# A change to a kernel

A Trainium2 kernel in raw Bass. Each change is traced through the code before it is run; then its result is given, and at the end why.

## The inputs

From the reference program:

~~~python
D_MODEL = 2048
BATCH = 1
SEQ = 512
DEPTH = 1
DEC_BATCH = 8
DEC_SEQ = 8
PAST_LEN = 4096
PAGE_SIZE = 128
D_PLE = 256
NORM_EPS = 1e-6
M_WIDTH = D_MODEL // 2
M_HEADS = 4
M_DH = M_WIDTH // M_HEADS
M_CONV = 4
M_CHUNK = 64
A_WIDTH = D_MODEL - M_WIDTH
A_HEADS = 16
A_DH = A_WIDTH // A_HEADS
A_KV = 4
A_GROUP = A_HEADS // A_KV
CMP_STRIDE = 16
CMP_LEN = 2 * CMP_STRIDE
CMP_HID = 64
SLC_BLK = 64
SLC_TOPN = 16
WINDOW = 512
Q_BLOCK = 128
KV_WIDTH = 6 * A_KV * A_DH
IN_SIZES = (M_WIDTH, M_WIDTH, M_WIDTH, M_HEADS, M_HEADS, A_WIDTH, KV_WIDTH, 3 * A_HEADS, A_WIDTH)
D_IN = sum(IN_SIZES)
SPLIT_AT = tuple(int(v) for v in np.cumsum(IN_SIZES)[:-1])
kernel_name = "hymba_mlstm_nsa_decoder_step"
~~~

The reference program's inputs, by name, type and shape:

~~~text
x_prompt: float32 [1, 512, 2048]
x_sample: float32 [8, 8, 2048]
cache_nsa_kv: float32 [1, 320, 128, 4, 4, 64]
cache_win_kv: float32 [1, 8, 512, 2, 4, 64]
state_mlstm_C: float32 [1, 8, 4, 256, 256]
state_mlstm_n: float32 [1, 8, 4, 256]
state_mlstm_m: float32 [1, 8, 4]
state_mlstm_conv: float32 [1, 8, 3, 1024]
page_table: int32 [8, 32]
p_prompt: float32 [1, 1, 512, 256]
p_sample: float32 [1, 8, 8, 256]
norm_w: float32 [1, 2048]
w_in: float32 [1, 2048, 6712]
m_conv_w: float32 [1, 4, 1024]
m_conv_b: float32 [1, 1024]
m_wq: float32 [1, 4, 256, 256]
m_wk: float32 [1, 4, 256, 256]
m_wv: float32 [1, 4, 256, 256]
m_b_i: float32 [1, 4]
m_b_f: float32 [1, 4]
m_norm_w: float32 [1, 4, 256]
a_q_norm: float32 [1, 64]
a_k_norm: float32 [1, 3, 64]
cmp_pe: float32 [1, 2, 32, 64]
cmp_w1: float32 [1, 2, 32, 64, 64]
cmp_w2: float32 [1, 2, 64, 64]
w_out: float32 [1, 2048, 2048]
ple_proj: float32 [1, 256, 2048]
ple_norm: float32 [1, 2048]
ple_gate: float32 [1, 2048, 2048]
~~~

## The kernel

This version passes the check below. Parts that the changes do not touch are left out, as marked.

~~~python
from contextlib import ExitStack
import numpy as np
import concourse.bass as bass
from concourse import mybir
F32 = mybir.dt.float32
F32R = mybir.dt.float32r
I32 = mybir.dt.int32
BF16 = mybir.dt.bfloat16
ALU = mybir.AluOpType
ACT = mybir.ActivationFunctionType
AX = mybir.AxisListType.X
P = 128
# ... lines 13 to 15 left out
NB = 8
# ... lines 17 to 22 left out
PAGE = 128
# ... lines 24 to 27 left out
AH, AD, KV = 16, 64, 4
GRP = AH // KV
AW = 1024
SEG, CLEN = 16, 32
BLK, TOPN = 64, 16
WIN = 512
CH = 512
# ... lines 35 to 46 left out
UP = 8
UC = UP * PAGE // SEG * KV
# ... lines 49 to 76 left out
ITEMS = ([("cmp", n) for n in range(4)] + [("key", n) for n in range(4)] + [("q", n) for n in range(8)]
         + [("val", n) for n in range(4)] + [(kind, n) for kind in ("u", "o", "z", "az") for n in range(8)] + [("gate", 0)])
NI = len(ITEMS)
# ... lines 80 to 82 left out
def nth(kinds, j):
    return sum(1 for kind, _ in ITEMS[:j + 1] if kind in kinds)
def project_in(nc, B, a, o):
    HALF, HK, RING = T // 2, KD // 2, 3
    STORED = ("cmp", "key", "val", "u", "az")
    halved = lambda ap: ap.rearrange("p (x t) -> p x t", x=2)
    with Semaphores(nc) as sem, ExitStack() as ctx:
        sb = lambda n, s, d=F32: ctx.enter_context(nc.sbuf_tensor(n, s, d, side="right"))
        ps = lambda n, s: ctx.enter_context(nc.psum_tensor(n, s, F32))
# ... lines 92 to 105 left out
        mm = ps("mm", [P, 3, 2, CH])
        aux = ps("aux", [P, 2, CH])
# ... lines 108 to 123 left out
        def _(sp):
            def load(m):
                if m >= 2 * NI:
# ... lines 127 to 164 left out
            for s in range(NI + 2):
# ... lines 166 to 171 left out
            for h in range(2):
                sp.wait_ge(wlo_done, 2 * NI)
                sp.dma_start(B.head_w[:, h], a["m_w"][h]).then_inc(B.head_w_in[h], 16)
            sp.dma_start(B.cpe[:], a["cmp_pe"]).then_inc(B.cw_in, 16)
            for i in range(3):
                sp.wait_ge(kv_out[i], 16 * sum(1 for j in range(NI) if ITEMS[j][0] in STORED and j % 3 == i))
            sp.wait_ge(row_out, 32 * nth(("o", "z"), NI - 1))
        @block.tensor
        def _(pe):
# ... lines 181 to 209 left out
            for s in range(NI + 1):
                if s < NI:
                    for h in range(2):
                        m = 2 * s + h
                        pe.wait_ge(whi_done, m + 1)
                        pe.wait_ge(wlo_done, m + 1)
                        if h == 0 and s >= 3:
                            pe.wait_ge(evac, s - 2)
                        for kk in range(HK):
                            k = h * HK + kk
                            if s == 0:
                                pe.wait_ge(xhi_done, k + 1)
                                pe.wait_ge(xlo_done, k + 1)
                            for i, (w, f) in enumerate(((whi, xhi), (whi, xlo), (wlo, xhi))):
                                for y in range(2):
                                    last = nc.tensor.matmul(mm[:, s % 3, y, 0:HALF], w[:, m % RING, kk, :], f[:, k, y * HALF:(y + 1) * HALF],
                                                            start=k == 0 and i == 0, stop=k == KD - 1 and i == 2)
                        last.then_inc(half_done, 1)
                if s == 1:
                    pe.wait_ge(ones_ready, 1)
                    pe.wait_ge(added, KD - 1)
                    for y in range(2):
                        last = nc.tensor.matmul(aux[:, y, 0:HALF], B.ones[:], rk[:, y * HALF:(y + 1) * HALF], start=True, stop=True)
# ... lines 233 to 238 stand in the diff
            step = Chain(act, act_step)
            small = [(B.plenw, a["ple_norm"]), (B.convw, a["conv_w"]), (B.convb, a["conv_b"]), (B.qnw, a["a_q_norm"]),
                     (B.knwc, a["k_norm_cols"]), (B.knw, a["a_k_norm"].partition_broadcast(P)), (B.cw2, a["cmp_w2"]), (B.bif, a["b_if"]),
                     (B.m0, a["m0"]), (B.ptab, a["page_table"]), (hist, a["conv_state"])]
            act.dma_start(B.normw[:], a["norm_w"]).then_inc(norm_in, 16)
            s_.preload_act_table_set("natural_log_exp_and_others")
            for dst, src in small:
                act.dma_start(dst[:], src).then_inc(small_in, 16)
            def high(m):
                if m >= 2 * NI:
                    return
                act.wait_ge(w_in[m % RING], 16 * (m // RING + 1))
                if m >= RING:
                    act.wait_ge(half_done, m - RING + 1)
                s_.activation(whi[:, m % RING], raw[:, m % RING], ACT.Copy).then_inc(whi_done, 1)
            def first(j):
                kind, n = ITEMS[j]
                src = stg[:, j % 3, :]
                if kind == "cmp":
# ... lines 258 to 329 left out
            for s in range(1, NI + 2):
# ... lines 331 to 333 left out
                if s <= NI:
                    first(s - 1)
                high(2 * s + 3)
        @block.vector
        def _(dve):
            v = nc.vector
            step = Chain(dve, dve_step)
            def low(m):
                if m >= 2 * NI:
# ... lines 343 to 422 left out
            def first(j):
# ... lines 424 to 427 left out
            v.memset(B.ones[:], 1.0).then_inc(ones_ready, 1)
# ... lines 429 to 468 left out
            for s in range(1, NI + 2):
                if s >= 2:
                    low(2 * s + 2)
                if s <= NI:
# ... lines 473 to 475 left out
                if s <= NI:
                    first(s - 1)
                low(2 * s + 3)
        @block.gpsimd
        def _(pool):
# ... lines 481 to 501 left out
def mlstm_units():
    first = lambda h: [("q", h, 0), ("q", h, 1), ("k", h, 0), ("k", h, 1)]
# ... lines 504 to 506 left out
    units = values(0) + first(0) + stacked(0) + turned(0)
    for h in range(MH):
        cs = [("cs", h, i) for i in range(2 * NB)]
        units += [("I", h, 0)]
        if h + 1 < MH:
            for j, u in enumerate(first(h + 1)):
# ... lines 513 to 523 left out
def mlstm_heads(nc, B, a, o):
# ... lines 525 to 529 left out
    with Semaphores(nc) as sem, ExitStack() as ctx:
        sb = lambda n, s, d=F32, side=None: ctx.enter_context(nc.sbuf_tensor(n, s, d, side=side))
        ps = lambda n, s: ctx.enter_context(nc.psum_tensor(n, s, F32))
# ... lines 533 to 559 left out
        pj = ps("m_pj", [P, RING, CH])
        st = ps("m_st", [P, 2, CH])
        nm = ps("m_nm", [P, 2, CH])
        ht = ps("m_ht", [P, 2, 2, P])
        pcol, pb = ht[:].rearrange("p x y c -> p (x y c)")[:, 0:80].rearrange("p (t w h) -> p t w h", t=5, w=4), st
        pbias, ph = st[:, 0, 0:4].rearrange("p (c x) -> p c x", c=2), st[:, 1, 0:2 * P].rearrange("p (c n) -> p c n", c=2)
        pk, pv = st[0:32, 0, 2 * P:4 * P], st[:, 1, 2 * P:4 * P]
        pt = st[:, 0, P:P + 64].rearrange("p (x n) -> p x n", x=2)
        halves = sb("cp_bias_halves", [P, 2])
        NC = NCMP_P
        first, second = B.cmpin[:, 0, 0:P], B.cmpin[:, 0, P:2 * P]
# ... lines 571 to 576 left out
        four = lambda r: r.rearrange("p (b t) -> p b t", t=TS).unsqueeze(2).to_broadcast([r.shape[0], NB, 4, TS])
# ... lines 578 to 597 left out
        def _(sp):
# ... lines 599 to 649 left out
        def _(pe):
            mm, tp = nc.tensor.matmul, nc.tensor.transpose
            def bank(u):
# ... lines 653 to 660 left out
            def keys_queries(h, behind):
                pe.wait_ge(w_in[h % 2], 16 * (h // 2 + 1))
                pe.wait_ge(ch_in[h % 2], 16 * (h // 2 + 1))
                for i, kind in enumerate(("q", "k")):
                    for dt in range(2):
                        out = bank((kind, h, dt))
                        for kt in range(2):
                            last = mm(out, w[:, h % 2, i, kt, dt * P:(dt + 1) * P], ch[:, h % 2, kt, 0:TP], start=kt == 0, stop=kt == 1)
                        last.then_inc(pj_done, 1)
                        if behind:
                            memories(h - 1, range(4 * (2 * i + dt), 4 * (2 * i + dt) + 4))
                            if h >= 2 and 2 * i + dt < 3:
                                features(h - 2, 2 * i + dt)
                if h >= 1:
                    pe.wait_ge(hv_ready, 5 * h - 5)
                for i in range(2):
                    for dt in range(2):
                        c0 = (2 * i + dt) * TSA
                        for kt in range(2):
                            last = mm(nm[:, 0, c0:c0 + TSA], w[:, h % 2, i, kt, dt * P:(dt + 1) * P], ch[:, h % 2, kt, TP:T],
                                      start=kt == 0, stop=kt == 1)
                last.then_inc(qs_done, 1)
# ... lines 683 to 688 stand in the diff
                    last.then_inc(pj_done, 1)
                pe.wait_ge(khq_ready, h + 1)
                for x in range(2):
                    out = bank(("ta", h, x))
                    for dt in range(2):
                        last = tp(out[:, dt * P:(dt + 1) * P], khq[:, dt, x * P:(x + 1) * P], B.ident[:])
                    last.then_inc(pj_done, 1)
            def values(h):
                for t, (t0, n) in enumerate(TILES):
                    out = bank(("v", h, t))
                    if t == 4:
                        pe.wait_ge(us_ready, h + 1)
                    for kt in range(2):
                        x = B.upad[:, 2 * h + kt, CONV - 1 + t0:CONV - 1 + t0 + n] if t < 4 else us[:, kt, :]
                        last = mm(out[0:n, 0:MD], x, w[:, h % 2, 2, kt, :], start=kt == 0, stop=kt == 1)
                    last.then_inc(pj_done, 1)
            def values_stacked(h):
                for x in range(2):
                    out = bank(("va", h, x))
                    for kt in range(2):
# ... lines 709 to 717 left out
            def scores(h):
                pe.wait_ge(qs_read, h + 1)
                for i in range(5):
# ... lines 721 to 725 left out
                    for kt in range(2):
                        if i < 4:
                            last = mm(st[:, s % 2, 0:TP - i * P], kh[:, kt, i * P:(i + 1) * P], qh[:, kt, i * P:TP],
                                      start=kt == 0, stop=kt == 1)
                        else:
                            last = mm(st[0:TSA, s % 2, 0:TSA], kh[:, kt, TP:T], qh[:, kt, TP:T], start=kt == 0, stop=kt == 1)
                    last.then_inc(st_done, 1)
            def from_state(h):
                out = bank(("I", h, 0))
# ... lines 735 to 743 left out
            def numerators(h):
                pe.wait_ge(ones_ready, 1)
                pe.wait_ge(pj_act, by_act["v", h, 4])
                for j in range(5):
# ... lines 748 to 753 left out
                    if j < 4:
                        for i in range(j + 1):
                            last = mm(nm[:, s % 2, 0:MD1], wgt[:, WCOL[i] + (j - i) * P:WCOL[i] + (j - i + 1) * P], vh[:, i, :], start=i == 0, stop=i == j)
                    else:
                        last = mm(nm[0:TSA, s % 2, 0:MD1], wgts[:], vh[0:TSA, 4, :], start=True, stop=True)
# ... lines 759 to 761 left out
            def memories(h, which):
                for i in which:
# ... lines 764 to 767 left out
                    mm(bank(("cs", h, i))[:, 0:MD2], ks[rows, x, dt * P:(dt + 1) * P], vs[rows, x, :],
                       start=True, stop=True).then_inc(pj_done, 1)
            def prompt_memory(h):
                for dt in range(2):
                    out = bank(("cp", h, dt))
# ... lines 773 to 817 left out
            spread_out(0)
            keys_turned(0)
            for h in range(MH):
                scores(h)
                from_state(h)
                if h + 1 < MH:
                    keys_queries(h + 1, True)
                else:
                    for i in range(3):
                        features(h - 1, i)
                        memories(h, range(5 * i, 5 * i + (5 if i < 2 else 6)))
                        if i:
                            compressed_hidden(i - 1)
                numerators(h)
                prompt_memory(h)
                if h + 1 < MH:
                    spread_out(h + 1)
                    values(h + 1)
                    values_stacked(h + 1)
                    keys_turned(h + 1)
# ... lines 838 to 847 stand in the diff
            step = Chain(act, act_step)
            def done(u):
                act.wait_ge(pj_done, number[u] + 1)
                return pj[:, number[u] % RING, :]
            def keys_queries(h):
                if h >= 1:
                    act.wait_ge(st_done, 5 * h)
                    act.wait_ge(qz_ready, h)
                    act.wait_ge(khq_ready, h)
                    act.wait_ge(pj_done, number["ta", h - 1, 1] + 1)
                for dst, kind, sc in ((qh, "q", 1.0), (kh, "k", 1.0 / 16)):
                    for dt in range(2):
                        s_.activation(dst[:, dt, 0:TP], done((kind, h, dt)), ACT.Copy, scale=sc).then_inc(pj_act, 1)
                        if h >= 2 and (kind, dt) != ("k", 1):
                            featured(h - 2, 2 * (kind == "k") + dt)
                act.wait_ge(qs_done, h + 1)
                for i, (dst, sc) in enumerate(((qh, 1.0), (kh, 1.0 / 16))):
                    last = s_.activation(dst[:, :, TP:T], nm[:, 0, 2 * i * TSA:(2 * i + 2) * TSA].rearrange("p (x t) -> p x t", x=2),
                                         ACT.Copy, scale=sc)
                last.then_inc(qs_read, 1)
# ... lines 868 to 919 left out
            for h in range(MH):
# ... lines 921 to 926 left out
                else:
# ... lines 928 to 931 left out
                    for c in range(2):
                        s_.activation(first[64 * c:64 * c + 64, :], ph[0:64, c, :], ACT.Copy)
# ... lines 934 to 971 left out
        def _(pool):
            step = Chain(pool, pool_step)
            g = nc.gpsimd
            def sample_u(h):
                if h >= 1:
                    pool.wait_ge(pj_done, number["va", h - 1, 1] + 1)
                for kt in range(2):
                    src = B.upad[:, 2 * h + kt, PADW:].rearrange("p (b x) -> p b x", x=SPAD)[:, :, CONV - 1:SPAD]
                    g.tensor_copy(us[:, kt, :].rearrange("p (b x) -> p b x", x=TS), src)
                    last = g.tensor_copy(quads(usq[:, kt, :]), src.unsqueeze(2).to_broadcast([P, NB, 4, TS]))
# ... lines 982 to 1036 left out
        def _(dve):
# ... lines 1038 to 1074 left out
            def weighted_scores(h):
                for i in range(5):
                    s = 5 * h + i
                    if i < 4:
# ... lines 1079 to 1081 left out
                        v.tensor_tensor(x, st[:, s % 2, 0:TP - i * P], x, ALU.mult).then_inc(st_used, 1)
                    else:
# ... lines 1084 to 1086 left out
                        v.tensor_tensor(wgts[:], st[0:TSA, s % 2, 0:TSA], wgts[:], ALU.mult).then_inc(st_used, 1)
# ... lines 1088 to 1092 left out
            def outputs(h):
# ... lines 1094 to 1096 left out
                for j in range(5):
# ... lines 1098 to 1100 left out
                    num = nm[0:n, s % 2, 0:MD1]
# ... lines 1102 to 1117 left out
            def compressed_sum():
# ... lines 1119 to 1121 left out
                v.tensor_tensor(hid, first[:, 0:4 * NC], second[:, 4:4 * NC + 4], ALU.add)
# ... lines 1123 to 1129 left out
            def compressed_keys():
# ... lines 1131 to 1138 left out
                step(v.tensor_tensor(kf, kf, cms.unsqueeze(2).to_broadcast([NC, KV, AD]), ALU.mult))
                v.tensor_tensor(kf, kf, B.knw[0:NC, 0:AD].unsqueeze(1).to_broadcast([NC, KV, AD]), ALU.mult).then_inc(k_ready, 1)
# ... lines 1141 to 1165 left out
            step(v.tensor_tensor(ends(rw), ends(gg), ends(gmax)[:, :, TS - 1:TS].to_broadcast([MH, NB, TS]), ALU.subtract))
            v.tensor_tensor(quads(rwq), four(gg[:, TP:T]), ends(gmax)[:, :, TS - 1:TS].unsqueeze(2).to_broadcast([MH, NB, 4, TS]), ALU.subtract)
            v.tensor_tensor(rdec.rearrange("p (b t) -> p b t", t=TS), B.m0[:].unsqueeze(2).to_broadcast([MH, NB, TS]),
# ... lines 1169 to 1176 left out
            values_low(0)
            sample_queries(0)
            dve.wait_ge(cols_ready, 1)
            dve.wait_ge(signed, 1)
            v.tensor_scalar(cola[:, 1], cola[:, 0], signs[:, 0:1], None, ALU.mult)
            v.tensor_scalar(cola[:, 2], cola[:, 0], part[:, 1:2], None, ALU.mult).then_inc(cola_ready, 1)
            dve.wait_ge(spread_used, 1)
            arguments(0)
            dve.wait_ge(cola_ready, 1)
            weighted_keys(0)
            for h in range(MH):
                weighted_scores(h)
                dve.wait_ge(state_in[h % 2], 16 * (h // 2 + 1))
                memories(h)
                if h + 1 < MH:
                    sample_queries(h + 1)
                outputs(h)
                if h + 1 < MH:
                    dve.wait_ge(spread_used, h + 2)
                    arguments(h + 1)
# ... lines 1197 to 1202 stand in the diff
    if u >= 2:
        sp.wait_ge(B.h_done, 2 * (u - 1))
    if numbers is None:
        numbers = page_numbers(sp, B, a, u)
    for i, page in enumerate(numbers):
        sp.dma_start(B.comp[:, (u % 2) * UP + i, :], a["pages"][bass.ds(page, 1), :, 0:CH].rearrange("x p c -> p (x c)")).then_inc(
            B.comp_in[u % 2], 16)
def hidden_step(nc, pe, B, pH, step):
    half_unit, k = divmod(step, 8)
    u, x = divmod(half_unit, 2)
    if k == 0:
        if x == 0:
            pe.wait_ge(B.comp_in[u % 2], 16 * UP * (u // 2 + 1))
        if half_unit >= len(pH):
            pe.wait_ge(B.h_split, half_unit + 1 - len(pH))
    slot = (u % 2) * UP
    last = nc.tensor.matmul(pH[half_unit % len(pH)][:], B.cw1[:, x, k, :], B.comp[:, slot:slot + UP, k * 64 + x * 32:k * 64 + x * 32 + 32],
                            start=k == 0, stop=k == 7)
    if k == 7:
        last.then_inc(B.h_done, 1)
def hidden_split(nc, act, B, pH, half_unit):
# ... lines 1224 to 1229 left out
    nc.scalar.activation(B.hid[rows, c, q * UC:(q + 1) * UC], pH[half_unit % len(pH)][0:64, :], ACT.Copy)
    nc.scalar.activation(B.htmp[rows, u % 2, :], pH[half_unit % len(pH)][64:128, :], ACT.Copy).then_inc(B.h_split, 1)
def hidden_added(nc, dve, B, u):
# ... lines 1233 to 1235 left out
    x = B.hid[:, c, q * UC - KV + lost:(q + 1) * UC - KV]
    nc.vector.tensor_tensor(x, x, B.htmp[:, u % 2, lost:UC], ALU.add).then_inc(B.h_sum, 1)
def attend_prompt(nc, B, a, o):
# ... lines 1239 to 1245 left out
    with Semaphores(nc) as sem, ExitStack() as ctx:
        sb = lambda n, s, d=F32: ctx.enter_context(nc.sbuf_tensor(n, s, d))
        ps = lambda n, s: ctx.enter_context(nc.psum_tensor(n, s, F32))
# ... lines 1249 to 1253 left out
        pS, pT, pO = ps("a_pS", [P, 2, 2, CH]), ps("a_pT2", [P, 2, CH]), ps("a_pO", [P, CH])
        pH = [ps("a_pH", [P, UC])]
# ... lines 1256 to 1265 left out
        def _(sp):
# ... lines 1267 to 1270 left out
        def _(pool):
# ... lines 1272 to 1284 left out
        def _(pe):
            mm, tp = nc.tensor.matmul, nc.tensor.transpose
            def scores(d):
# ... lines 1288 to 1295 left out
                for g2 in range(2):
                    half = slice(64 * g2, 64 * g2 + 64)
                    mm(pS[:, d % 2, g2, 0:(qt + 1) * P], B.qT[half, f, qt * P:(qt + 1) * P],
                       kt[half, f // GRP, 0:(qt + 1) * P], start=True, stop=False)
                for g2 in range(2):
                    last = mm(pS[:, d % 2, g2, qt * P:(qt + 1) * P], B.ident16[:], B.causal[:], start=False, stop=True)
# ... lines 1302 to 1331 left out
            def compressed_scores(gp, bank):
                for qt in range(4):
                    for j in range(GRP):
                        c0 = ((qt % 2) * GRP + j) * 64
                        last = mm(pS[:, bank, qt // 2, c0:c0 + 64], B.qT[:, gp * GRP + j, qt * P:(qt + 1) * P],
# ... lines 1337 to 1346 left out
            scores(1)
            for g in range(2):
                for k in range(16):
                    hidden_step(nc, pe, B, pH, 16 * g + k)
                compressed_turned(g)
            for d in range(ND):
                if d == LATE:
                    pe.wait_ge(p_ready, 2 * d + 2)
                    compressed_scores(1, d % 2)
                elif d + 2 < ND:
                    scores(d + 2)
                for k in range(STEPS):
                    hidden_step(nc, pe, B, pH, 32 + STEPS * d + k)
                if d == LATE:
                    scores(d + 2)
                if d == LATE + 7:
                    pe.wait_ge(t_copied, d)
                    for g in range(2, KV):
                        compressed_turned(g)
                turned(d)
# ... lines 1367 to 1372 stand in the diff
            def copied(d):
                f, y, qt = duos[d]
                k = d // 4
                act.wait_ge(t_done, d + 1)
                if qt == 0 and k >= 2:
                    act.wait_ge(o_done, k - 1)
                s_.activation(probT[:, k % 2, :, 0:qt + 1, qt * P:(qt + 1) * P],
                              pT[:, :, 0:(qt + 1) * P].rearrange("p x (t q) -> p x t q", q=P), ACT.Copy).then_inc(t_copied, 1)
            def compressed_exp(g):
                act.wait_ge(cm_ready, g + 1)
                s_.activation(pc[:, g, :, 0:NC], pc[:, g, :, 0:NC], ACT.Exp).then_inc(c_exp, 1)
            def compressed_copied(g):
                act.wait_ge(ct_done, g + 1)
                s_.activation(pcT[:, g, :], pT[:, g % 2, :], ACT.Copy).then_inc(ct_ready, 1)
            for g in range(2):
                compressed_exp(g)
            for g in range(2):
                for x in range(2):
                    hidden_split(nc, act, B, pH, 2 * g + x)
                compressed_copied(g)
            for d in range(ND):
# ... lines 1394 to 1397 left out
                for g2 in range(2):
                    s_.activation(prob[:, d % 2, g2, 0:(qt + 1) * P], pS[:, d % 2, g2, 0:(qt + 1) * P], ACT.Exp, bias=nmx[:, d, g2:g2 + 1],
                                  accum_out=rs[:, d, g2:g2 + 1]).then_inc(p_ready, 1)
                if d >= 2 and d % 2 == 0:
                    hidden_split(nc, act, B, pH, 4 + d // 2 - 1)
# ... lines 1403 to 1410 left out
            hidden_split(nc, act, B, pH, 4 + ND // 2 - 1)
# ... lines 1412 to 1415 left out
        def _(dve):
            v = nc.vector
            step = Chain(dve, dve_step)
            def compressed_masked(g, bank):
                dve.wait_ge(cs_done, g // 2 + 1)
                v.tensor_tensor(pc[:, g, :, :].rearrange("p (t h) n -> p t h n", h=GRP)[:, :, :, 0:NC],
                                pS[:, bank].rearrange("p x (t h g n) -> p (x t) h g n", t=2, h=GRP, g=2)[:, :, :, g % 2, 0:NC],
                                B.cmpmask[:, :, 0:NC].unsqueeze(2).to_broadcast([P, 4, GRP, NC]), ALU.add).then_inc(cs_read, 1)
            def compressed(g):
# ... lines 1425 to 1428 left out
                v.tensor_tensor(pos, pos, cmx[:, g, :].unsqueeze(2).to_broadcast([P, 4 * GRP, NC]), ALU.subtract).then_inc(cm_ready, 1)
            def compressed_prob(g):
# ... lines 1431 to 1437 left out
                v.tensor_tensor(pos, pos, csum[:, g, :].unsqueeze(2).to_broadcast([P, 4 * GRP, NC]), ALU.mult).then_inc(c_prob, 1)
# ... lines 1439 to 1441 left out
            def maximum(d):
                f, y, qt = duos[d]
                dve.wait_ge(s_done, d + 1)
                v.tensor_reduce(nmx[:, d, :], pS[:, d % 2, :, 0:(qt + 1) * P], AX, ALU.max, negate=True).then_inc(max_ready, 1)
# ... lines 1446 to 1486 left out
def attend_samples(nc, B, a, o):
    NC, NQ, QP = NCMP_S, PAST // CH, NPG // 4
    NH, PARTS = KV * NC, NQ + 1
    with Semaphores(nc) as sem, ExitStack() as ctx:
        sb = lambda n, s, d=F32: ctx.enter_context(nc.sbuf_tensor(n, s, d))
        ps = lambda n, s: ctx.enter_context(nc.psum_tensor(n, s, F32))
        kvp = sb("s_kv", [P, NPG, CH])
        wnd, cw2 = sb("s_wnd", [P, 2 * 2 * WIN]), sb("s_cw2", [P, P])
        SC = sb("s_scores", [P, PAST + TSA])
        sig = sb("s_sigmoid", [P, KV * PAST // SEG])
        hidg = sb("s_hidg", [P, KV, NC + 1])
        kcn, kcms = sb("s_kcn", [P, 2, KV * AD]), sb("s_kcms", [P, 2 * KV])
        kcT, vc = sb("s_kcT", [P, 2, 256]), sb("s_vc", [P, 2, KV * AD])
        probT = sb("s_probT", [P, 2, 4, P])
        pgp, imp, top = sb("s_pgp", [32, 264]), sb("s_imp", [32, 72]), sb("s_top", [32, 2, 8])
        bias = sb("s_bias", [P, NBLK])
        mx, rs, col = sb("s_mx", [P, 16]), sb("s_rs", [P, 16]), sb("s_col", [P, 8])
        out, gcol = sb("s_out", [P, 3, P]), sb("s_gcol", [P, 3, NB])
        diag, pick, mine = sb("s_diag", [P, P]), sb("s_pick", [P, 64]), sb("s_mine", [TSA, NB])
        az = sb("s_az", [P, 8, TSA])
        pw, pc = SC[:, 0:WIN + TSA], SC[:, 1024:1024 + NC]
        pcT = SC[:, 1280:1536].rearrange("p (n r) -> p n r", r=P)
        pwT = SC[:, 2048:2048 + 5 * P].rearrange("p (n r) -> p n r", r=P)
        csq = SC[:, 3072:3584]
        turn_t, spreadg = SC[0:TSA, 0:TS], SC[0:TSA, TS:TS + 3 * P].rearrange("p (y c) -> p y c", y=3)
        chunk = lambda j: SC[:, j * CH:(j + 1) * CH] if j < NQ else SC[:, PAST:PAST + TSA]
        newmask = lambda b: B.newmask[:, b * TSA:(b + 1) * TSA]
        gate = sig[:, 0:NH]
# ... lines 1515 to 1520 stand in the diff
            "s_gate_parts", "s_mine_ready", "s_gates_done", "s_gates_read", "s_consts"))
        ws_done, wm_ready, w_prob, wt_done, wt_ready, wo_done = (sem(n) for n in (
            "s_ws", "s_wm", "s_wprob", "s_wt", "s_wtr", "s_wo"))
        cs_done, cm_ready, c_exp, c_prob, ct_done, ct_ready, co_done = (sem(n) for n in (
            "s_cs", "s_cm", "s_cexp", "s_cprob", "s_ct", "s_ctr", "s_co"))
        pg_read, sel_mask, bias_done, bias_read = sem("s_pg"), sem("s_selmask"), sem("s_bias_done"), sem("s_bias_read")
        ss_done, sc_evac, mx_ready, p_ready, t_done, t_copied, pv_done = (sem(n) for n in (
            "s_ss", "s_sce", "s_mxr", "s_p", "s_t", "s_tc", "s_pv"))
        sig_ready, hid_ready, kv_done, kc_copied, ms_ready, rstd_ready, kcn_ready, kt_done, kcT_ready = (
            sem(n) for n in ("s_sig", "s_hid", "s_kvd", "s_kcc", "s_ms", "s_rstd", "s_kcnr", "s_kt", "s_kcTr"))
        x_ready, xa_done, out_ready = sem("s_x"), sem("s_xa"), sem("s_outr")
        act_step, dve_step, pool_step = sem("s_act_step"), sem("s_dve_step"), sem("s_pool_step")
        block = ctx.enter_context(nc.Block())
        def load_kv(eng, b, q):
            load_pages(eng, B.ptab, a["pages"], kvp, 1, b * NPG, q * QP, (q + 1) * QP, kv_in[q])
        @block.sync
        def _(sp):
            sp.dma_start(wnd[:], a["win_pages"][0]).then_inc(wnd_in, 16)
            load_unit(sp, B, a, UNITS_EARLY + 1)
# ... lines 1540 to 1549 left out
                    load_unit(sp, B, a, u + 1)
                if b + 1 < NB:
                    sp.wait_ge(pv_done, PARTS * b + 2)
                    load_kv(sp, b + 1, 0)
                    sp.wait_ge(pv_done, PARTS * b + 6)
                    load_kv(sp, b + 1, 2)
            sp.wait_ge(hid_ready, NB)
            for i, n in enumerate((64, 48, 16)):
                sp.wait_ge(B.cat_stored[i], n)
            w_out = a["w_out"].rearrange("(k p) n -> p k n", p=P)
            for ks in (slice(0, KD // 2), slice(KD // 2, KD)):
                sp.dma_start(B.w_raw0[:, ks, :], w_out[:, ks, 0:2 * P]).then_inc(B.w_first, 16)
            for i in range(4):
                n = T if i < 2 else TP
                sp.dma_start(B.feat[:, 4 * i:4 * i + 4, 0:n], B.cat_dram[4 * i:4 * i + 4, :, 0:n].rearrange("k p t -> p k t")).then_inc(B.cat_in[i], 16)
        @block.tensor
        def _(pe):
            mm, tp = nc.tensor.matmul, nc.tensor.transpose
            filled = [16 * UNITS_EARLY]
            def fill(n):
# ... lines 1570 to 1575 stand in the diff
                for nt in range(2):
                    n = min(P, NC - nt * P)
                    for g in range(KV):
# ... lines 1579 to 1584 stand in the diff
                        n = min(P, NC - nt * P)
                        last = tp(pS[:, 0, gp * 256 + nt * P:gp * 256 + nt * P + n], kcn[0:n, nt, gp * P:(gp + 1) * P], B.ident[0:n, 0:n])
                last.then_inc(kt_done, 1)
            def window_scores(b):
                pe.wait_ge(wnd_in, 16 * (b + 1))
                if b:
                    pe.wait_ge(sc_evac, PARTS * b)
                    pe.wait_ge(x_ready, 3 * b - 1)
                for gp in range(2):
                    mm(pS[half(gp), 1, :], B.qblk[:, gp, b, :], wnd[:, gp * WIN:(gp + 1) * WIN], start=True, stop=True)
                for gp in range(2):
# ... lines 1596 to 1606 stand in the diff
                    n = min(P, NC - nt * P)
# ... lines 1608 to 1613 stand in the diff
                for nt in range(2):
                    n = min(P, NC - nt * P)
                    for gp in range(2):
                        last = mm(pO[half(gp), 0, 0:P], pcT[0:n, nt, half(gp)], vc[0:n, nt, gp * P:(gp + 1) * P], start=nt == 0, stop=nt == 1)
                last.then_inc(co_done, 1)
            def window_turned(b):
                pe.wait_ge(w_prob, b + 1)
                pe.wait_ge(pg_read, b + 1)
                for i in range(4):
# ... lines 1623 to 1628 stand in the diff
                        v0 = 2 * WIN + i * 256 + gp * P
                        mm(pO[half(gp), 1, 0:P], pwT[:, i, half(gp)], wnd[:, v0:v0 + P], start=i == 0, stop=False)
                for gp in range(2):
                    last = mm(pO[half(gp), 1, 0:P], pwT[0:TSA, 4, half(gp)], B.vwin_new[:, gp * P:(gp + 1) * P], start=False, stop=True)
                last.then_inc(wo_done, 1)
            def block_bias(b):
                pe.wait_ge(sel_mask, b + 1)
                mm(pT[:, 1, 0:NBLK], B.unfold[:], imp[:, 0:NBLK], start=True, stop=True).then_inc(bias_done, 1)
            def scores(b, j):
                if j < NQ and j % 2 == 0:
                    pe.wait_ge(kv_in[j // 2], 16 * QP * (b + 1))
                if j >= 2:
                    pe.wait_ge(sc_evac, PARTS * b + j - 1)
                for gp in range(2):
                    if j < NQ:
                        last = mm(pS[half(gp), j % 2, :], B.qblk[:, gp, b, :], kvp[:, 4 * j:4 * j + 4, gp * P:(gp + 1) * P], start=True, stop=True)
                    else:
# ... lines 1646 to 1651 stand in the diff
                elif j == 1:
                    pe.wait_ge(bias_read, b + 1)
                if j < NQ:
                    for i in range(4):
                        last = tp(pT[:, j % 2, i * P:(i + 1) * P], SC[:, j * CH + i * P:j * CH + (i + 1) * P], B.ident[:])
                else:
                    last = tp(pT[0:TSA, j % 2, 0:P], chunk(NQ), B.ident[:])
                last.then_inc(t_done, 1)
            def values(b, q):
                pe.wait_ge(t_copied, PARTS * b + q + 1)
                if q == 0:
                    pe.wait_ge(x_ready, 3 * b + 1)
                for i in range(4 if q < NQ else 1):
                    for g in range(KV):
                        rows, own = slice(32 * g, 32 * g + 32), half(g % 2)
                        if q < NQ:
                            v0 = 256 + g * AD
                            last = mm(pO[rows, 0, own], probT[:, q % 2, i, rows], kvp[:, 4 * q + i, v0:v0 + AD],
                                      start=q == 0 and i == 0, stop=False)
                        else:
                            last = mm(pO[rows, 0, own], probT[0:TSA, q % 2, 0, rows], B.vsel_new[:, g * AD:(g + 1) * AD],
# ... lines 1673 to 1678 stand in the diff
                last.then_inc(xa_done, 1)
            def gates():
                pe.wait_ge(gate_parts, 1)
                pe.wait_ge(mine_ready, 1)
                for y in range(3):
                    last = mm(pO[:, 0, y * NB:(y + 1) * NB], spreadg[:, y, :], mine[:], start=True, stop=True)
                last.then_inc(gates_done, 1)
            for b in range(NB):
                if b == 0:
                    fill(8)
                    gates()
                    window_scores(0)
                    pe.wait_ge(consts, 1)
                else:
                    window_scores(b)
                    fill(8)
                    gather(b - 1)
                second_layer(b)
                fill(8)
                keys_turned(b)
                if b:
                    fill(3)
                compressed_scores(b)
                if b:
                    fill(5)
                compressed_turned(b)
                if b:
                    fill(4)
                compressed_values(b)
                window_turned(b)
                window_values(b)
                block_bias(b)
                if b == 0:
                    fill(16)
                for j in range(PARTS):
                    scores(b, j)
                fill(4)
                for j in range(PARTS + 1):
                    if j < PARTS:
                        turned(b, j)
# ... lines 1719 to 1724 stand in the diff
            step = Chain(act, act_step)
            def split(b, i):
                half_unit = 2 * UNITS_EARLY + 4 * b + i
                if half_unit < 2 * NU:
                    hidden_split(nc, act, B, pH, half_unit)
            def sigmoid(c, part):
                if c >= NB:
                    return
                if part == 0:
                    act.wait_ge(B.h_sum, NPG // UP * (c + 1))
                    step(s_.activation(gate, B.hid[:, c, 0:NH], ACT.Exp, bias=B.hbias_neg[:, 0:1], scale=-1.0))
                elif part == 1:
                    step(s_.activation(gate, gate, ACT.Ln, bias=1.0))
                else:
                    s_.activation(gate, gate, ACT.Exp, scale=-1.0).then_inc(sig_ready, 1)
            for part in range(3):
                sigmoid(0, part)
            for b in range(NB):
                c = b + 1
                act.wait_ge(wm_ready, b + 1)
                s_.activation(pw[:, 0:WIN], pS[:, 1, :], ACT.Exp, bias=mx[:, 13:14], accum_out=rs[:, 13:14])
# ... lines 1746 to 1760 left out
                s_.activation(kcT[:, :, 0:NC], pS[:, 0, :].rearrange("p (g n) -> p g n", g=2)[:, :, 0:NC], ACT.Copy,
                              scale=B.knwc[:, 2:3]).then_inc(kcT_ready, 1)
                act.wait_ge(cm_ready, b + 1)
                s_.activation(pc, pS[:, 0, 0:NC], ACT.Exp, bias=mx[:, 12:13], accum_out=rs[:, 12:13]).then_inc(c_exp, 1)
# ... lines 1765 to 1788 left out
        def _(dve):
# ... lines 1790 to 1801 left out
            def scaled(y, bank, by):
                v.scalar_tensor_tensor(out[:, y, :], pO[:, bank, 0:P], by, diag[:], ALU.mult, ALU.mult).then_inc(x_ready, 1)
# ... lines 1804 to 1810 left out
            for y in range(3):
                last = v.tensor_tensor(spreadg[:, y, :].rearrange("p (h t) -> p h t", t=TS),
                                       B.gsig[0:TSA, 4, y * AH:(y + 1) * AH].unsqueeze(2).to_broadcast([TSA, AH, TS]),
                                       turn_t.unsqueeze(1).to_broadcast([TSA, AH, TS]), ALU.mult)
# ... lines 1815 to 1823 left out
            v.tensor_scalar(B.newmask[:].rearrange("p (b x) -> p b x", x=TSA + TS)[:, :, 0:TS],
                            B.col8[:].unsqueeze(1).to_broadcast([P, NB, TS]), B.row_tf[:, 0:1], NEG, ALU.is_gt, ALU.mult)
# ... lines 1826 to 1837 left out
            for b in range(NB):
# ... lines 1839 to 1842 left out
                step(v.tensor_tensor(pS[:, 1, 0:TS], pS[:, 1, 0:TS], B.winmask[:], ALU.add))
                step(v.tensor_reduce(mx[:, 14:15], pS[:, 1, :], AX, ALU.max))
# ... lines 1845 to 1852 left out
                v.tensor_tensor(k3, k3, kcms[:].unsqueeze(2).to_broadcast([P, 2 * KV, AD]), ALU.mult).then_inc(kcn_ready, 1)
# ... lines 1854 to 1858 left out
                v.tensor_reduce(mx[:, 12:13], pS[:, 0, 0:NC], AX, ALU.max, negate=True).then_inc(cm_ready, 1)
# ... lines 1860 to 1881 left out
                for j in range(PARTS):
                    dve.wait_ge(ss_done, PARTS * b + j + 1)
                    if j < NQ:
                        blocked = lambda r: r.rearrange("p (k x) -> p k x", x=BLK)
                        by = bias[:, 8 * j:8 * j + 8].unsqueeze(2).to_broadcast([P, 8, BLK])
                        last = v.tensor_tensor_reduce(blocked(chunk(j)), blocked(pS[:, j % 2, :]), by, 1.0, -3e38, ALU.add, ALU.max, mx[:, j:j + 1])
                    else:
                        last = v.tensor_tensor_reduce(chunk(j), pS[:, j % 2, 0:TSA], newmask(b), 1.0, -3e38, ALU.add, ALU.max, mx[:, j:j + 1])
# ... lines 1890 to 1916 left out
        def _(pool):
# ... lines 1918 to 1931 left out
def load_pages(eng, ptab, pages, dst, part, first, begin, end, sem):
    numbers = [eng.value_load(ptab[0:1, first + i:first + i + 1], min_val=0, max_val=pages.shape[0] - 1) for i in range(begin, end)]
    for i, page in zip(range(begin, end), numbers):
        eng.dma_start(dst[:, i, :], pages[bass.ds(page, 1), :, part * CH:(part + 1) * CH].rearrange("x p c -> p (x c)")).then_inc(sem, 16)
def project_out(nc, B, a, o):
    HALF, WCH = T // 2, 2 * P
    NC = D // WCH
    halves = [slice(0, HALF), slice(HALF, T)]
    with Semaphores(nc) as sem, ExitStack() as ctx:
        sb = lambda n, s, d=F32: ctx.enter_context(nc.sbuf_tensor(n, s, d))
        ps = lambda n, s: ctx.enter_context(nc.psum_tensor(n, s, F32))
# ... lines 1943 to 1951 left out
        mm, pp, tr = ps("o_mm", [P, 2, 2, CH]), ps("o_pp", [P, 2, CH]), ps("o_tr", [P, 2, CH])
# ... lines 1953 to 1969 left out
        def _(sp):
# ... lines 1971 to 1979 left out
            def store(j):
                rows, first = slice(j * P, (j + 1) * P), 0
                if j == KD - 1:
                    first = HALF
# ... lines 1984 to 1986 left out
                sp.dma_start(o["y_prompt"][rows, first:TP], h[:, j, first:TP]).then_inc(stored, 16)
# ... lines 1988 to 1997 left out
                    store(2 * (c - NC) - 5)
            for j in range(KD - 6, KD):
                store(j)
            sp.wait_ge(stored, 32 * KD + 16)
        @block.tensor
        def _(pe):
            def block_of(j, k):
                for i, (w, f) in enumerate(((whi, fhi), (whi, flo), (wlo, fhi))):
                    for x, cols in enumerate(halves):
                        last = nc.tensor.matmul(mm[:, j % 2, x, 0:HALF], w[:, j % 2, k, :], f[:, k, cols],
                                                start=k == 0 and i == 0, stop=k == KD - 1 and i == 2)
                return last
            def projected(jj):
                if jj == 0:
                    pe.wait_ge(plo_done, 1)
                pe.wait_ge(jlo_done, jj + 1)
                if jj >= 1:
                    pe.wait_ge(y_ready, jj)
                for k in range(2):
# ... lines 2017 to 2022 stand in the diff
                    pe.wait_ge(wlo_done, k // 4 + 1)
                pe.wait_ge(hi_done, k + 1)
                pe.wait_ge(lo_done, k + 1)
                for j in range(2):
                    block_of(j, k)
            for j in range(2):
                for k in range(KD // 2, KD):
                    if j == 0:
                        if k % 4 == 0:
                            pe.wait_ge(whi_done, k // 4 + 1)
                            pe.wait_ge(wlo_done, k // 4 + 1)
                        pe.wait_ge(hi_done, k + 1)
                        pe.wait_ge(lo_done, k + 1)
                    last = block_of(j, k)
                last.then_inc(mm_done, 1)
            for j in range(2, 2 * KD):
                pe.wait_ge(whi_done, tiles_done(j + 1))
                pe.wait_ge(wlo_done, tiles_done(j + 1))
                if j < KD + 2:
# ... lines 2042 to 2054 left out
                if j == KD:
                    pe.wait_ge(summed, KD)
                    for x, cols in enumerate(halves):
                        last = nc.tensor.matmul(tr[:, x, 0:HALF], B.ones[:], total[:, cols], start=True, stop=True)
                    last.then_inc(ssq_done, 1)
        @block.scalar
        def _(act):
# ... lines 2062 to 2106 left out
            step(s_.activation(halved(rstd[:]), tr[:, :, 0:HALF], ACT.Ln, bias=B.eps[:, 0:1], scale=1.0 / D))
# ... lines 2108 to 2120 left out
        def _(dve):
# ... lines 2122 to 2180 left out
        def _(pool):
# ... lines 2182 to 2190 left out
def step_kernel(nc, a, o):
    ctx = ExitStack()
    with ctx:
        B = Buffers()
        sb = lambda n, s, d=F32: ctx.enter_context(nc.sbuf_tensor(n, s, d))
        B.ones = sb("ones", [P, P])
        B.eps = sb("eps", [P, 1])
        B.plenw = sb("plenw", [P, KD])
        mixers = ctx.enter_context(ExitStack())
        mix = lambda n, s, d=F32: mixers.enter_context(nc.sbuf_tensor(n, s, d))
        B.ident = mix("ident", [P, P])
        B.fold = mix("fold", [P, 32])
        B.unfold = mix("unfold", [32, P])
        B.winmask = mix("winmask", [P, TS])
        B.row_tf = mix("row_tf", [P, 1])
        B.col8 = mix("col8", [P, TS])
        B.normw = mix("normw", [P, KD])
        B.convw = mix("convw", [P, 8, CONV])
        B.convb = mix("convb", [P, 8])
        B.qnw = mix("qnw", [P, 1])
        B.knwc = mix("knwc", [P, 3])
        B.knw = mix("knw", [P, 3 * AD])
        B.cw2 = mix("cw2", [P, AD])
        B.bif = mix("bif", [P, 1])
        B.m0 = mix("m0_row", [MH, NB])
        B.ptab = mix("ptab", [1, NB * NPG], I32)
        B.hbias, B.hbias_neg = mix("hbias", [P, 1]), mix("hbias_neg", [P, 1])
        B.qblk = mix("qblk", [P, 2, NB, 64])
        B.ksel_new = mix("ksel_new", [P, 2, TSA])
        B.kwin_new = mix("kwin_new", [P, 2, TSA])
        B.vsel_new = mix("vsel_new", [TSA, KV * AD])
        B.vwin_new = mix("vwin_new", [TSA, KV * AD])
        B.gsig = mix("gsig", [P, 5, 3 * AH])
        B.region = ctx.enter_context(nc.sbuf_tensor("region", [P, 24 * P], F32, side="right"))
        B.in_raw = B.region[:].rearrange("p (r k c) -> p r k c", r=3, k=KD // 2)
        B.head_w = B.region[:].rearrange("p (x i k c) -> p x i k c", x=2, i=3, k=2)
        B.cw1 = B.region[:, 0:16 * P].rearrange("p (x k c) -> p x k c", x=2, k=8)
        B.row_sum, B.row_max = (B.region[:, (16 + i) * P:(17 + i) * P].rearrange("p (d g) -> p d g", g=2) for i in range(2))
        B.cpe = mix("cmp_pe_in", [P, 2, 2, 8])
        B.head_w_in = [ctx.enter_context(nc.semaphore(f"head_w_in{i}")) for i in range(2)]
        B.cw_in = ctx.enter_context(nc.semaphore("cw_in"))
        B.win_kept = ctx.enter_context(nc.semaphore("win_kept"))
        B.comp_in = [ctx.enter_context(nc.semaphore(f"comp_in{i}")) for i in range(2)]
        B.cat_stored = [ctx.enter_context(nc.semaphore(f"cat_stored{i}")) for i in range(3)]
        B.cat_in = [ctx.enter_context(nc.semaphore(f"cat_in{i}")) for i in range(4)]
        B.w_first = ctx.enter_context(nc.semaphore("w_first"))
        B.h_done, B.h_split, B.h_sum = (ctx.enter_context(nc.semaphore(n)) for n in ("h_done", "h_split", "h_sum"))
        B.cat_dram = nc.dram_tensor("cat_scratch", (KD, P, T), F32, kind="Internal").ap()
        B.gates_dram = nc.dram_tensor("gates_scratch", (2, T, MW), F32, kind="Internal").ap()
        B.ch_dram = nc.dram_tensor("conv_scratch", (8, P, T), F32, kind="Internal").ap()
        B.az_dram = nc.dram_tensor("az_scratch", (8, P, T), F32, kind="Internal").ap()
        with ExitStack() as prompt:
# ... lines 2243 to 2260 left out
            B.wide = ctx.enter_context(nc.sbuf_tensor("wide", [P, NPG * CH], F32, side="right"))
# ... lines 2262 to 2264 left out
            B.comp = B.wide[:, 0:2 * UP * CH].rearrange("p (n c) -> p n c", c=CH)
# ... lines 2266 to 2268 left out
            B.hid = B.wide[:, 2 * UP * CH:2 * UP * CH + NB * KV * PAST // SEG].rearrange("p (b c) -> p b c", b=NB)
# ... lines 2270 to 2273 left out
def lay_out(i):
# ... lines 2275 to 2296 left out
    w_in = w_in.reshape(2, 8, 128, NI, 128).transpose(3, 0, 2, 1, 4).reshape(2 * NI, 128, 8, 128)
# ... lines 2298 to 2329 left out
def kernel(**inputs):
# ... lines 2331 to 2336 left out
    outs = {name: nc.dram_tensor(name, shape, F32, kind="ExternalOutput").ap() for name, (shape, _) in OUTS.items()}
# ... lines 2338 to 2350 left out
~~~

## The check

Each version is built for the chip and then run in the instruction-level simulator with its race detector on. The run must end, and the outputs must be finite and agree with the reference within bounds. A version can fail by a data race, a semaphore race, a deadlock, NaN or inf, wrong values, a read of memory that it has not written, or a refusal by the build. The simulator fills memory that was never written with NaN and refuses most reads of bytes that still belong to an earlier tile.

## Change 1, to the kernel above

~~~diff
--- before.py
+++ after.py
@@ -233,6 +233,7 @@
                     last.then_inc(ssq_done, 1)
                 if s >= 1:
                     aside(s - 1)
+            keep_running(nc, B, mm[:, NI % 3, 0, 0:UC], 5)
         @block.scalar
         def _(act):
             s_ = nc.scalar
@@ -683,6 +684,8 @@
             def keys_turned(h):
                 pe.wait_ge(qs_read, h + 1)
                 for t in range(4):
+                    if h == 0 and t == 3:
+                        keep_running(nc, B, nm[:, 1, 0:UC], 4)
                     out = bank(("t", h, t))
                     for dt in range(2):
                         last = tp(out[:, dt * P:(dt + 1) * P], kh[:, dt, t * P:(t + 1) * P], B.ident[:])
@@ -838,10 +841,12 @@
             compressed_kv()
             for i in range(3):
                 features(MH - 1, i)
+                keep_running(nc, B, st[:, 1, 0:UC], (1, 1, 3)[i])
             pe.wait_ge(k_ready, 1)
             for gp in range(2):
                 last = tp(pt[:, gp, 0:NC], kf[:, 2 * gp:2 * gp + 2, :].rearrange("p x d -> p (x d)"), B.ident[0:NC, 0:NC])
             last.then_inc(t_done, 1)
+            keep_running(nc, B, st[:, 1, 0:UC], 5)
         @block.scalar
         def _(act):
             s_ = nc.scalar
@@ -1197,6 +1202,9 @@
                     values_low(h + 1)
                     weighted_keys(h + 1)
             compressed_keys()
+def keep_running(nc, B, bank, n):
+    for _ in range(n):
+        nc.tensor.matmul(bank, B.ones[:], B.ones[:].unsqueeze(1).to_broadcast([P, 2, P]), start=True, stop=True)
 def page_numbers(sp, B, a, u):
     return [sp.value_load(B.ptab[0:1, u * UP + i:u * UP + i + 1], min_val=0, max_val=a["pages"].shape[0] - 1) for i in range(UP)]
 def load_unit(sp, B, a, u, numbers=None):
@@ -1367,6 +1375,7 @@
                 if d % 4 == 0 and d:
                     values(d // 4 - 1)
             values(ND // 4 - 1)
+            keep_running(nc, B, pS[:, 0, 0, 0:UC], 5)
         @block.scalar
         def _(act):
             s_ = nc.scalar
@@ -1515,6 +1524,7 @@
         half = lambda gp: slice(64 * gp, 64 * gp + 64)
         pS, pT, pO = (ps(n, [P, 2, CH]) for n in ("s_pS", "s_pT", "s_pO"))
         pH = [ps(f"s_pH{i}", [P, UC]) for i in range(2)]
+        pW = ps("s_pW", [P, UC])
         kv_in = [sem(f"s_kv_in{i}") for i in range(4)]
         az_in, wnd_in = sem("s_az_in"), sem("s_wnd_in")
         gate_parts, mine_ready, gates_done, gates_read, consts = (sem(n) for n in (
@@ -1570,6 +1580,8 @@
                 for step in range(filled[0], min(filled[0] + n, 16 * NU)):
                     hidden_step(nc, pe, B, pH, step)
                 filled[0] += n
+            def unfilled(b, first, late, last):
+                keep_running(nc, B, pW[:], {0: first, NB - 2: late, NB - 1: last}.get(b, 0))
             def second_layer(b):
                 pe.wait_ge(hid_ready, b + 1)
                 pe.wait_ge(t_copied, PARTS * b)
@@ -1579,6 +1591,7 @@
                         last = mm(pT[0:n, nt, g * P:(g + 1) * P], hidg[:, g, nt * P:nt * P + n], cw2[:], start=True, stop=True)
                 last.then_inc(kv_done, 1)
             def keys_turned(b):
+                unfilled(b, 1, 0, 6)
                 pe.wait_ge(kcn_ready, b + 1)
                 for gp in range(2):
                     for nt in range(2):
@@ -1596,11 +1609,13 @@
                     last = mm(pO[half(gp), 1, 256:256 + TSA], B.qblk[:, gp, b, :], B.kwin_new[:, gp, :], start=True, stop=True)
                 last.then_inc(ws_done, 1)
             def compressed_scores(b):
+                unfilled(b, 1, 0, 1)
                 pe.wait_ge(kcT_ready, b + 1)
                 for gp in range(2):
                     last = mm(pS[half(gp), 0, 0:NC], B.qblk[:, gp, b, :], kcT[:, gp, 0:NC], start=True, stop=True)
                 last.then_inc(cs_done, 1)
             def compressed_turned(b):
+                unfilled(b, 3, 0, 3)
                 pe.wait_ge(c_prob, b + 1)
                 pe.wait_ge(kc_copied, 2 * b + 2)
                 for nt in range(2):
@@ -1608,6 +1623,7 @@
                     tp(pT[0:n, 0, nt * P:(nt + 1) * P], pc[:, nt * P:nt * P + n], B.ident[:])
                 mm(pT[0:32, 1, 0:NC], B.fold[:], pc, start=True, stop=True).then_inc(ct_done, 1)
             def compressed_values(b):
+                unfilled(b, 1, 0, 1)
                 pe.wait_ge(ct_ready, b + 1)
                 if b:
                     pe.wait_ge(out_ready, b)
@@ -1623,6 +1639,7 @@
                     tp(pT[:, 0, i * P:(i + 1) * P], pw[:, i * P:(i + 1) * P], B.ident[:])
                 tp(pT[0:TSA, 1, 256:256 + P], pw[:, WIN:WIN + TSA], B.ident[:]).then_inc(wt_done, 1)
             def window_values(b):
+                unfilled(b, 1, 0, 1)
                 pe.wait_ge(wt_ready, b + 1)
                 for i in range(4):
                     for gp in range(2):
@@ -1646,6 +1663,8 @@
                         last = mm(pS[half(gp), j % 2, 0:TSA], B.qblk[:, gp, b, :], B.ksel_new[:, gp, :], start=True, stop=True)
                 last.then_inc(ss_done, 1)
             def turned(b, j):
+                if j == 0:
+                    unfilled(b, 0, 3, 3)
                 pe.wait_ge(p_ready, PARTS * b + j + 1)
                 if j >= 2:
                     pe.wait_ge(t_copied, PARTS * b + j - 1)
@@ -1673,6 +1692,7 @@
                                       start=False, stop=True)
                 last.then_inc(pv_done, 1)
             def gather(b):
+                unfilled(b, 0, 3, 2)
                 pe.wait_ge(x_ready, 3 * b + 3)
                 for y in range(3):
                     last = mm(pO[:, 0, 256:320], out[:, y, :], pick[:], start=y == 0, stop=y == 2)
@@ -1719,6 +1739,7 @@
                     if j >= 1:
                         values(b, j - 1)
             gather(NB - 1)
+            keep_running(nc, B, pW[:], 4)
         @block.scalar
         def _(act):
             s_ = nc.scalar
@@ -2017,6 +2038,7 @@
                     for i, (w, f) in enumerate(((jhi, phi), (jhi, plo), (jlo, phi))):
                         for x, cols in enumerate(halves):
                             nc.tensor.matmul(pp[:, x, 0:HALF], w[:, k, :], f[:, k, cols], start=k == 0 and i == 0, stop=k == 1 and i == 2)
+            keep_running(nc, B, tr[:, 0, 0:UC], 6)
             for k in range(KD // 2):
                 if k % 4 == 0:
                     pe.wait_ge(whi_done, k // 4 + 1)
~~~

### Trace

**Step 1. The hunks, in order.**
- project_in, PE tail: 5 matmuls into `mm[:, NI % 3, 0, 0:UC]`.
- mlstm_heads, `keys_turned`: at h = 0, t = 3, 4 matmuls into `nm[:, 1, 0:UC]`.
- mlstm_heads, PE tail: 1, 1, 3 matmuls after the last `features`, then 5 after `t_done`, all into `st[:, 1, 0:UC]`.
- New helper `keep_running`: stationary `B.ones`, moving `B.ones` broadcast to [P, 2, P], no semaphore.
- attend_prompt, PE tail: 5 into `pS[:, 0, 0, 0:UC]`.
- attend_samples: new PSUM tensor `s_pW` [P, UC]; `unfilled` called before the waits in seven PE helpers; 4 more after the last gather.
- project_out: 6 into `tr[:, 0, 0:UC]` before the k loop.

**Step 2. The helper.** `UC = UP * PAGE // SEG * KV` = 8·128/16·4 = 256. The moving operand has 2·128 = 256 columns and the stationary has 128, so the output is [128, 256] fp32, or 1 KiB inside one 2 KiB bank. A flat output with a 3-D moving operand already occurs in `hidden_step` (8 × 32 into [P, UC]). The partition dimension of the broadcast is untouched; the zero step is in the free dimension. Both operands are fp32 in SBUF and the output is PSUM. This is legal for TensorE.

**Step 3. Who writes `B.ones`?** It is allocated in `step_kernel` by the outermost `sb`, so it outlives `mixers`. The write is `v.memset(B.ones[:], 1.0).then_inc(ones_ready, 1)`. In project_in the PE meets `pe.wait_ge(ones_ready, 1)` at s = 1, and the new calls stand after the loop. Later phases come after that block. project_out reads the same tensor for `total`, so it is still the constant there. No printed line rewrites it.

**Step 4. project_in bank.** NI = 4+4+8+4+32+1 = 53, so slot 53 % 3 = 2. Item s = 50 used slot 2 last (52 uses slot 1, 51 uses slot 0). The last printed evac wait is at s = 52: `pe.wait_ge(evac, s - 2)`, that is 50, which covers items 0 to 49. Item 50 needs evac 51. Is anything else in front? At s = 53 the PE runs `aside(52)`, the gate item, whose body is left out. `B.gsig` is token-major [P, 5, 48] while the product is feature-major, so the gate rows have to be turned. That turning would need item 52 staged, which comes after item 50 if evacuation goes in item order. The closing wait is in the left-out lines, so this stays plausible rather than proven.

**Step 5. `nm` bank 1 at h = 0.** `keys_queries` writes only `nm[:, 0, c0:...]`. `keys_turned(0)` stands before `numerators(0)`, whose j = 1 writes `nm[:, 1, 0:MD1]` with start=True at i = 0 on the same queue. Matmuls complete in program order, so the filler cannot land over a numerator. Nothing printed reads bank 1 before that numerator. Closed on the printed lines.

**Step 6. `st` bank 1 at the mlstm tail.** `ph = st[:, 1, 0:2P]` is exactly the filler's range, and `pv = st[:, 1, 2P:4P]` is the rest of the same bank. The last `ph` must have been copied (`s_.activation(first[...], ph[0:64, c, :])`) and summed before `compressed_kv` can multiply it, so `ph` is dead. For `pv` the columns are disjoint, and a finished group loses only its written bits. A reader of `pv` on another engine would still share the bank with the filler; the Trainium skill's PSUM page treats that as a collision even with disjoint columns. Is `pv` read before `features(MH - 1, 0)` ends? The reader and the waits inside `features` are left out. A risk of B remains. The last 5 go to bank 1 while `pt` is read from bank 0, which is apart.

**Step 7. attend_prompt.** `pS[:, 0, 0]` last holds scores of an even d, ND-2. `values(ND // 4 - 1)` needs `probT` of the last duos, copied after `turned`, which needs `prob`, and that comes after both the maximum and the exponential read `pS`. The final compressed scores were read mid-loop. The bank is free.

**Step 8. Space for `s_pW`.** pS, pT and pO are [P, 2, 512] fp32, 4 KiB each, so 12 KiB. Two pH are 1 KiB each: 14 KiB. pW adds 1 KiB: 15 KiB = 15360 bytes of 16384. By bytes it fits. If every PSUM tensor took whole banks, the count would be 2+2+2+1+1 = 8 before and 9 after, which is a refusal. Which rule does `nc.psum_tensor` follow? One-bank padding is stated for tile pools, not for this call. attend_prompt has 4+2+1 banks and a single pH, which hints at one bank each, as does the wait on `pg_read` before writing columns 256 onwards of `pT` bank 1. The printed lines do not settle it.

**Step 9. Would packing place pW beside something live?** In allocation order pH0 and pH1 would fill bank 6, and pW would start bank 7 alone. No pH group is cleared by a pW start=True, and no engine reads pW. With packing there is no hazard from pW.

**Step 10. `unfilled` by hand.** The map is {0: first, 6: late, 7: last}.
- b = 0: keys_turned 1, compressed_scores 1, compressed_turned 3, compressed_values 1, window_values 1.
- b = 3: `.get` gives 0 and the range is empty.
- b = 6: 3 in `turned` at j = 0, and 3 in `gather(6)`, called in iteration 7.
- b = 7: 6, 1, 3, 1, 1, then 3, then 2 in gather.

No call stands inside an open group of pS, pT or pO, and each targets pW only. No increments move, so every wait count is unchanged. `filled[0]` is untouched. The helpers contain no wait, so no cycle appears.

**Step 11. project_out.** `tr` bank 0 is first used by the real code at j == KD with start=True, on the same PE queue, and ACT reads it only after `ssq_done`. The six fillers precede all of that. The sum written later overwrites them. mm and pp banks are separate.

**Step 12. Trailing matmuls without an increment.** The fillers at the ends of four blocks signal nobody. In the next phase the printed ACT and DVE accesses to PSUM wait on PE semaphores raised by later matmuls, and those complete after the fillers in program order. `B.ones` is not overwritten.

**Step 13. Weighing.** No operand, value or semaphore count is wrong on the printed lines. First to be met would be a build refusal over `s_pW` if PSUM tensors round up to banks; next a bank conflict with `pv` or with item 50. None is certain. By bytes pW fits, and the other targets are dead or fresh banks. The riskiest new access is the filler in `st[:, 1, 0:UC]` beside `pv`. `ph` is closed by its copy to `first`; the line for `pv` is not printed. The forecast leans to a pass, with the refusal as the main alternative.

Verdict before the run: it passes the check (chance of passing: 62 in 100).

### Result

The version was refused by the build.

~~~text
AssertionError: ran out of PSUM while allocating tensor s_pW (dt.float32[128, 256])
  line 2360, in kernel: step_kernel(nc, ins, outs)
  line 2293, in step_kernel: attend_samples(nc, B, a, o)
  line 1527, in attend_samples: pW = ps("s_pW", [P, UC])
  line 1501, in <lambda>: ps = lambda n, s: ctx.enter_context(nc.psum_tensor(n, s, F32))
~~~

## Trying a fix

Step 8 left this open: `s_pW`, float32[128, 256], asked for at `pW = ps("s_pW", [P, UC])`, is the ninth bank of eight. A repair must reuse banks already held; at each call site one bank of `pS`, `pT` or `pO` is idle, whereas `pH` may still be being read.

~~~diff
--- before.py
+++ after.py
@@ -1525,5 +1525,4 @@
         pS, pT, pO = (ps(n, [P, 2, CH]) for n in ("s_pS", "s_pT", "s_pO"))
         pH = [ps(f"s_pH{i}", [P, UC]) for i in range(2)]
-        pW = ps("s_pW", [P, UC])
         kv_in = [sem(f"s_kv_in{i}") for i in range(4)]
         az_in, wnd_in = sem("s_az_in"), sem("s_wnd_in")
@@ -1581,6 +1580,6 @@
                     hidden_step(nc, pe, B, pH, step)
                 filled[0] += n
-            def unfilled(b, first, late, last):
-                keep_running(nc, B, pW[:], {0: first, NB - 2: late, NB - 1: last}.get(b, 0))
+            def unfilled(bank, b, first, late, last):
+                keep_running(nc, B, bank, {0: first, NB - 2: late, NB - 1: last}.get(b, 0))
             def second_layer(b):
                 pe.wait_ge(hid_ready, b + 1)
@@ -1592,5 +1591,5 @@
                 last.then_inc(kv_done, 1)
             def keys_turned(b):
-                unfilled(b, 1, 0, 6)
+                unfilled(pS[:, 0, 0:UC], b, 1, 0, 6)
                 pe.wait_ge(kcn_ready, b + 1)
                 for gp in range(2):
@@ -1610,5 +1609,5 @@
                 last.then_inc(ws_done, 1)
             def compressed_scores(b):
-                unfilled(b, 1, 0, 1)
+                unfilled(pS[:, 1, 0:UC], b, 1, 0, 1)
                 pe.wait_ge(kcT_ready, b + 1)
                 for gp in range(2):
@@ -1616,5 +1615,5 @@
                 last.then_inc(cs_done, 1)
             def compressed_turned(b):
-                unfilled(b, 3, 0, 3)
+                unfilled(pS[:, 1, 0:UC], b, 3, 0, 3)
                 pe.wait_ge(c_prob, b + 1)
                 pe.wait_ge(kc_copied, 2 * b + 2)
@@ -1624,5 +1623,5 @@
                 mm(pT[0:32, 1, 0:NC], B.fold[:], pc, start=True, stop=True).then_inc(ct_done, 1)
             def compressed_values(b):
-                unfilled(b, 1, 0, 1)
+                unfilled(pS[:, 0, 0:UC], b, 1, 0, 1)
                 pe.wait_ge(ct_ready, b + 1)
                 if b:
@@ -1640,5 +1639,5 @@
                 tp(pT[0:TSA, 1, 256:256 + P], pw[:, WIN:WIN + TSA], B.ident[:]).then_inc(wt_done, 1)
             def window_values(b):
-                unfilled(b, 1, 0, 1)
+                unfilled(pO[:, 1, 0:UC], b, 1, 0, 1)
                 pe.wait_ge(wt_ready, b + 1)
                 for i in range(4):
@@ -1665,5 +1664,5 @@
             def turned(b, j):
                 if j == 0:
-                    unfilled(b, 0, 3, 3)
+                    unfilled(pT[:, 0, 0:UC], b, 0, 3, 3)
                 pe.wait_ge(p_ready, PARTS * b + j + 1)
                 if j >= 2:
@@ -1693,5 +1692,5 @@
                 last.then_inc(pv_done, 1)
             def gather(b):
-                unfilled(b, 0, 3, 2)
+                unfilled(pS[:, 0, 0:UC], b, 0, 3, 2)
                 pe.wait_ge(x_ready, 3 * b + 3)
                 for y in range(3):
@@ -1740,5 +1739,5 @@
                         values(b, j - 1)
             gather(NB - 1)
-            keep_running(nc, B, pW[:], 4)
+            keep_running(nc, B, pS[:, 0, 0:UC], 4)
         @block.scalar
         def _(act):
~~~

Eight banks remain. Waits already met free each target: `sc_evac` or `t_copied` for `pS` bank 0, `c_prob` before the compressed values, `w_prob` for `pO` bank 1, `wt_ready` for `pT` bank 0. The new risk is `pS` bank 1 after `kcn_ready`: it needs ACT's window exponential first, likely through `rstd_ready` on left-out lines. The build refusal could also have hidden the `pv` or item 50 hazards. No counts move, so a pass is favoured. Chance of passing: 79 in 100.

The patched version failed with a data race.

~~~text
PsumBankConflict: PSUM bank conflict (core 0): DVE READ(m_st) and the earlier PE WRITE(m_st) both use PSUM bank 4, partitions 0-31, and nothing orders them: the earlier instruction is PE instruction #5762 and engine DVE is only synchronized with PE instructions through #5752. Two engines may not access one 2048-byte PSUM bank within the same 32-partition quadrant at the same time, reads included and whether or not their bytes overlap (here partitions 0-127 on PE and 0-30 on DVE): the bank is one single-ported RAM per partition and the hardware does not arbitrate. On trn2 the NEFF runs to completion and NRT reports TRAINIUM_NC_ERROR_TYPE_PSUM_COLLISION (NRT_EXEC_COMPLETED_WITH_ERR, code 1004), a colliding read can return corrupted data and a colliding Activation or DVE write is mostly dropped; measured for every pairing of a PE write, an Activation read or write and a DVE read or write in one block, clean across quadrants and across banks. Order the two with a semaphore wait, or put them on different banks. (neuron-cc's scheduler fences such pairs, in a pass concourse does not run; Ti
~~~

### A second try, on top of the first

The first fault is gone: the build allocates PSUM, and a second fault shows that it hid. A PE write of `m_st`, instruction #5762 on partitions 0-127, shares PSUM bank 4 with a DVE read of partitions 0-30, while DVE is synchronized only through #5752. The end of the message is cut. That is the `st` bank of step 6: `pv = st[:, 1, 2 * P:4 * P]` is likely what DVE reads, and the filler `st[:, 1, 0:UC]` after `features(MH - 1, i)` is the writer; disjoint columns do not help. The repair needs a bank whose readers have finished. `nm` was last read by `outputs(MH - 1)`, and `keys_queries` guards it with five `hv_ready` counts per head, so count `5 * MH` frees it. Both tail calls move there.

~~~diff
--- before.py
+++ after.py
@@ -842,10 +842,11 @@
             for i in range(3):
                 features(MH - 1, i)
-                keep_running(nc, B, st[:, 1, 0:UC], (1, 1, 3)[i])
+                pe.wait_ge(hv_ready, 5 * MH)
+                keep_running(nc, B, nm[:, 0, 0:UC], (1, 1, 3)[i])
             pe.wait_ge(k_ready, 1)
             for gp in range(2):
                 last = tp(pt[:, gp, 0:NC], kf[:, 2 * gp:2 * gp + 2, :].rearrange("p x d -> p (x d)"), B.ident[0:NC, 0:NC])
             last.then_inc(t_done, 1)
-            keep_running(nc, B, st[:, 1, 0:UC], 5)
+            keep_running(nc, B, nm[:, 0, 0:UC], 5)
         @block.scalar
         def _(act):
~~~

The wait orders the fillers after the last reads of `nm`, whose real groups are over, and `pv` keeps its bank to itself. DVE needs only earlier PE work for `outputs(MH - 1)`, so no deadlock is expected, though part of that function is left out. Remaining risks are a left-out use of `nm` and a later bank conflict in attend_samples, above all `pS` bank 1 after `kcn_ready`. These temper the forecast of a pass. Chance of passing: 77 in 100.

The patched version passed the check.

The pass bears out whole-bank counting and the move away from `m_st`; the patched version was not run on a chip. It cures both faults. Filler counts stay, but the fillers lose their own bank, and those after `features` now wait for `hv_ready`, as do the last two `features` calls, which stand behind the first of these waits. That `pv` is the DVE read, that a filler after `features` is the PE write, and that count `5 * MH` frees `nm` rest on left-out lines. At b = 0, `pS` bank 0 needed no wait in `keys_turned`, contrary to "Waits already met free each target".

## Why change 1 failed

Two rules decide. For the refusal: every PSUM tensor here takes whole 2 KiB banks, of which the Trainium skill's PSUM page gives eight per partition. Before the change `attend_samples` held exactly eight, as `attend_prompt` does with 4 + 2 + 1 + 1. By bytes `s_pW` would have brought the total to only 15 of 16 KiB, so the refusal fits rounding up to banks and not packing.

For the race: two engines may not use one bank within a 32-partition quadrant unless something orders them, whatever the columns; the same page has it. Before the change no filler stood behind the last `features` in `st`, so the later DVE read of that bank had no unsynchronized PE write to meet. A PE write needs an order against every use of its bank by another engine in the same quadrant, not only dead columns; the semaphore-free helper supplies none itself, and at this place no earlier wait did.

On a chip. The build refuses this version, so no program exists and nothing reaches a chip.

The trace in hindsight. Step 8 reached the deciding count and then left it open; step 13 named it as the first thing to be met and still forecast a pass. What tipped it was the byte total. Printed evidence leaned the other way: both attention phases come to exactly eight by banks, `attend_prompt` with one `pH` and `attend_samples` with two. Step 8 noted the first hint and gave it no weight. Its other hint, the wait on `pg_read`, concerns reuse of `pT` and says nothing of allocation. Step 9 reasoned about a packed layout with `pW` alone in bank 7, which the refusal rules out.

Step 6 named the second fault, a filler in `st[:, 1, 0:UC]` beside a reader on another engine, and kept it open. The first try's run showed a conflict on `m_st`, so the risk was real and only hidden by the build's stop. Step 13 called this the riskiest new access and still leaned to a pass. The conflict that step 4 left open at item 50 did not appear in the run that passed.

To carry over. When a change adds a PSUM tensor in raw Bass, count whole 2 KiB banks per tensor against eight as well as bytes; a 1 KiB tensor was refused here with 2 KiB free by bytes. When it adds a matmul into an existing bank, find what orders it against every other engine's use of that bank in the same 32-partition quadrants, whether that use comes before or after it and whatever the columns.
